# A change to a kernel

A Trainium2 kernel in Tile. Each change is traced through the code before it is run; then its result is given, and at the end why.

## The inputs

From the reference program:

~~~python
D_MODEL = 1024
BATCH = 1
SEQ = 1024
DEPTH = 2
N_A_LAYERS = DEPTH // 2
N_B_LAYERS = DEPTH - N_A_LAYERS
GDN_HEADS = 8
GDN_DK = 128
GDN_DV = 128
GDN_KDIM = GDN_HEADS * GDN_DK
GDN_VDIM = GDN_HEADS * GDN_DV
QKV_DIM = 2 * GDN_KDIM + GDN_VDIM
GDN_PROJ_DIM = QKV_DIM + GDN_VDIM + 2 * GDN_HEADS
CONV_WIDTH = 4
CHUNK = 64
SB_HEADS = 8
SB_DH = D_MODEL // SB_HEADS
SB_DIM = SB_HEADS * SB_DH
Q_BLOCK = 128
D_FF = -(-8 * D_MODEL // (3 * 256)) * 256
EPS = 1e-6
kernel_name = "yoco_gated_deltanet_stick_breaking"
_drawn_inputs = setup_inputs
def setup_inputs(seed: int = 0) -> dict:
    key = jax.random.key(seed)
    ks = jax.random.split(key, 17)
    f32 = jnp.float32
    def dense(k, shape, fan_in, scale=1.0):
        return jax.random.normal(k, shape, f32) * (scale * fan_in ** -0.5)
    def gain(k, shape):
        return 1.0 + 0.02 * jax.random.normal(k, shape, f32)
    out_scale = (2 * DEPTH) ** -0.5
    x = jax.random.normal(ks[0], (BATCH, SEQ, D_MODEL), f32)
    attn_norm = gain(ks[1], (DEPTH, D_MODEL))
    ffn_norm = gain(ks[2], (DEPTH, D_MODEL))
    gdn_w_in = dense(ks[3], (N_A_LAYERS, D_MODEL, GDN_PROJ_DIM), D_MODEL)
    gdn_conv_w = jax.random.normal(ks[4], (N_A_LAYERS, CONV_WIDTH, QKV_DIM), f32) * CONV_WIDTH ** -0.5
    gdn_a_log = jnp.log(jax.random.uniform(ks[5], (N_A_LAYERS, GDN_HEADS), f32, 1.0, 16.0))
    dt = jnp.exp(jax.random.uniform(ks[6], (N_A_LAYERS, GDN_HEADS), f32,
                                    math.log(1e-3), math.log(1e-1)))
    gdn_dt_bias = dt + jnp.log(-jnp.expm1(-dt))
    gdn_o_gain = gain(ks[7], (N_A_LAYERS, GDN_DV))
    gdn_w_out = dense(ks[8], (N_A_LAYERS, GDN_VDIM, D_MODEL), GDN_VDIM, out_scale)
    kv_norm = gain(ks[9], (D_MODEL,))
    w_kv = dense(ks[10], (D_MODEL, 2 * SB_DIM), D_MODEL)
    k_gain = gain(ks[11], (SB_DH,))
    sb_w_q = dense(ks[12], (N_B_LAYERS, D_MODEL, SB_DIM), D_MODEL)
    sb_q_gain = gain(ks[13], (N_B_LAYERS, SB_DH))
    sb_w_out = dense(ks[14], (N_B_LAYERS, SB_DIM, D_MODEL), SB_DIM, out_scale)
    ffn_w_gu = dense(ks[15], (DEPTH, D_MODEL, 2 * D_FF), D_MODEL)
    ffn_w_down = dense(ks[16], (DEPTH, D_FF, D_MODEL), D_FF, out_scale)
    return {"x": x, "attn_norm": attn_norm, "ffn_norm": ffn_norm,
            "gdn_w_in": gdn_w_in, "gdn_conv_w": gdn_conv_w, "gdn_a_log": gdn_a_log,
            "gdn_dt_bias": gdn_dt_bias, "gdn_o_gain": gdn_o_gain, "gdn_w_out": gdn_w_out,
            "kv_norm": kv_norm, "w_kv": w_kv, "k_gain": k_gain,
            "sb_w_q": sb_w_q, "sb_q_gain": sb_q_gain, "sb_w_out": sb_w_out,
            "ffn_w_gu": ffn_w_gu, "ffn_w_down": ffn_w_down}
def setup_inputs(seed=0):
    import zlib
    import numpy as np
    out = dict(_drawn_inputs(seed))
    spreads = {}
    factors = {'attn_norm': 5.203,
     'ffn_norm': 4.965,
     'gdn_o_gain': 8.0,
     'kv_norm': 23.269,
     'k_gain': 22.451,
     'sb_q_gain': 22.782}
    for name, (base, spread) in spreads.items():
        noise = np.random.default_rng([zlib.crc32(name.encode()), seed]).standard_normal(out[name].shape)
        drawn = base * np.exp(spread * noise) if base else spread * noise
        out[name] = __import__('jax').numpy.asarray(drawn.astype(out[name].dtype))
    for name, factor in factors.items():
        out[name] = (out[name] * factor).astype(out[name].dtype)
    return out
~~~

## The kernel

This version passes the check below. Parts that the changes do not touch are left out, as marked.

~~~python
from contextlib import ExitStack
import concourse.bass as bass
import concourse.tile as tile
from concourse import mybir
from concourse.masks import make_identity
from concourse._compat import with_exitstack
F32 = mybir.dt.float32
F32R = mybir.dt.float32r
U8 = mybir.dt.uint8
AF = mybir.ActivationFunctionType
ALU = mybir.AluOpType
AX = mybir.AxisListType
PSUM = bass.MemoryType.PSUM
DRAM = bass.MemoryType.DRAM
P = 128
# ... lines 16 to 38 left out
):
    nc = tc.nc
    act, dve, pool, pe, sp = nc.scalar, nc.vector, nc.gpsimd, nc.tensor, nc.sync
    x2, out2 = x[0], out[0]
    S, D = x2.shape
    NT = S // P
    KT = D // P
    H = gdn_a_log.shape[1]
    CW = gdn_conv_w.shape[1]
    NU = gdn_conv_w.shape[2] // P
    FF = ffn_w_down.shape[1]
    NF = FF // P
    HB = S // 2
    NTH = NT // 2
    DK = P
    def pool_(name, bufs=1, space=None):
# ... lines 55 to 57 left out
    main = pool_("main")
    pu = pool_("pu", 3, PSUM)
    pi = pool_("pi", 5, PSUM)
    dpool = pool_("dpool", 1, DRAM)
    def u_tile():
        return pu.tile([P, HB], F32, tag="u", name="ups")
    def i_tile(shape=(P, 4, P)):
        return pi.tile(list(shape), F32, tag="i", name="ips")
    def n_tile(shape=(P, S)):
        return main.tile(list(shape), F32, tag="n", name="n", bufs=4)
    def x_tile(dt=F32R):
        return main.tile([P, HB], dt, tag="x", name="x", bufs=4 * KT)
    def bc(ap, n=P):
        return ap.unsqueeze(2).broadcast_to([ap.shape[0], ap.shape[1], n])
    ident = cpool.tile([P, P], F32, name="ident")
# ... lines 73 to 79 left out
    def split(raw, tag, bufs, shape=None, where=None):
        shape = list(raw.shape) if shape is None else shape
        where = main if where is None else where
        hi = where.tile(shape, F32R, tag=tag, name=tag + "h", bufs=bufs)
        lo = where.tile(shape, F32R, tag=tag, name=tag + "l", bufs=bufs)
        act.copy(hi, raw)
        dve.tensor_tensor(lo, raw, hi, op=ALU.subtract)
        return hi, lo
    def raw_tile(shape):
        return main.tile(shape, F32, tag="raw", name="raw", bufs=3)
    def col_raw(w2, c0):
        raw = raw_tile([P, KT, P])
        sp.dma_start(raw, w2[:, c0 : c0 + P].rearrange("(kt p) c -> p kt c", p=P))
        return raw
    def col_unit(w2, c0, gain=None):
        raw = col_raw(w2, c0)
        if gain is not None:
            for k in range(0, KT, 2):
                ks = slice(k, k + 2)
                pool.tensor_tensor(raw[:, ks], raw[:, ks], bc(gain[:, ks]), op=ALU.mult)
        return split(raw, "w", 4)
    def row_unit(w2, r, tag, bufs, where):
        raw = raw_tile([P, D])
        sp.dma_start(raw, w2[r * P : (r + 1) * P, :])
        return split(raw, tag, bufs, where=where)
    def proj_steps(xT, w, take, m=P):
        for hf in range(2):
            yield from proj_half(xT, w, take, hf, m)
    def proj_half(xT, w, take, hf, m=P):
        wh, wl = w
        o = u_tile()[:m]
        for kt in range(KT):
# ... lines 112 to 118 left out
    def proj_two_steps(norm, pairs):
        for hf in range(2):
            if hf == 1:
                norm.half()
            for w, take, *m in pairs:
                yield from proj_half(norm.xT, w, take, hf, *m)
    class Lookahead:
        def __init__(self, units, load, ahead=2):
            self.todo, self.load, self.ready = list(units), load, []
            self.fill(ahead)
        def fill(self, n):
            while len(self.ready) < n and self.todo:
                self.ready.append(self.load(self.todo.pop(0)))
        def get(self):
            w = self.ready.pop(0)
            self.fill(1)
            return w
    def run(gen):
        for _ in gen:
            pass
    def proj(*args, **kw):
        run(proj_steps(*args, **kw))
# ... lines 141 to 157 left out
    class Norm:
        def __init__(self, gain, odd_act=True):
            self.gain, self.odd_act, self.xT, self.hn, self.todo = gain, odd_act, [], [], []
        def tile(self, ht):
            n = n_tile()
            ss = main.tile([P, 1], F32, tag="nss", name="nss", bufs=4)
            act.activation(n, ht, AF.Square, scale=float(D) ** -0.5, accum_out=ss)
            (pool if self.odd_act else dve).tensor_scalar(ss, ss, EPS, None, op0=ALU.add)
            power = pool.tensor_tensor(ss, ss, mhalf[:, 0:1], op=ALU.pow)
            if self.odd_act and len(self.hn) % 2:
                act.activation(n, ht, AF.Copy, scale=ss)
            else:
                self.behind = (power, dve.tensor_scalar(n, ht, ss, None, op0=ALU.mult))
            self.hn.append(n)
        def half(self, n=KT):
            if not self.todo:
                self.xT.append([])
                self.todo, self.hn = [(self.hn, kt) for kt in range(KT)], []
            for hn, kt in self.todo[:n]:
                ps = i_tile()
                for j in range(NTH):
                    pe.transpose(ps[:, j, :], hn[j][:, kt * P : (kt + 1) * P], ident)
                xh, xl = x_tile(), x_tile()
                psf = ps.rearrange("p a b -> p (a b)")
                if self.gain is None:
                    act.copy(xh, psf)
                    dve.tensor_tensor(xl, psf, xh, op=ALU.subtract)
                else:
                    g = self.gain[:, kt : kt + 1]
                    act.activation(xh, psf, AF.Copy, scale=g)
                    dve.scalar_tensor_tensor(xl, psf, g, xh, op0=ALU.mult, op1=ALU.subtract)
                self.xT[-1].append((xh, xl))
            self.todo = self.todo[n:]
        def row(self, t, nh, ht):
            if nh == 1:
                self.tile(ht)
            k = (MIXER_ROWS if self.gain is not None else FFN_ROWS).get(2 * t + nh, 0)
            if k:
                self.half(k)
    def down_steps(hid, w, put):
        n = len(hid)
        for t in range(NT):
            hf, c = divmod(t, NTH)
            sl = slice(c * P, (c + 1) * P)
            for nh in range(2):
                ns = slice(nh * HB, (nh + 1) * HB)
                ps = u_tile()
                for i in range(n):
                    ah, al = hid[i][hf]
                    wh, wl = w[i]
                    pe.matmul(ps, ah[:, sl], wh[:, ns], start=i == 0, stop=False)
                    pe.matmul(ps, ah[:, sl], wl[:, ns], start=False, stop=False)
                    pe.matmul(ps, al[:, sl], wh[:, ns], start=False, stop=i == n - 1)
                put(t, nh, ps)
                yield 642 * n
    def out_load(oT, hd, n=S):
        raw = raw_tile([P, S])
        sp.dma_start(raw[:, :n], oT[hd][:, :n])
        return raw
    def out_hid(oT, heads, raws=None, last=None):
        hid = [[] for _ in heads]
        if raws is None:
            raws = [out_load(oT, hd, S if last is None or hd != heads[-1] else HB) for hd in heads]
        for hf in range(2):
            for parts, raw in zip(hid, raws):
                src = raw[:, hf * HB : (hf + 1) * HB]
                if last is not None and hf == 1 and parts is hid[-1]:
                    src = last
                ah, al = x_tile(), x_tile()
                act.copy(ah, src)
                (dve, pool)[hf].tensor_tensor(al, src, ah, op=ALU.subtract)
# ... lines 229 to 235 stand in the diff
            for i, cost in enumerate(steps):
                yield cost
                if i == NT - 1:
                    out.append(fn(*args))
        return out, gen()
    def add_into(acc):
        fresh = not acc
        def put(t, nh, ps):
            if fresh:
                if nh == 0:
                    acc.append([])
                acc[t].append(x_tile(F32))
                act.copy(acc[t][nh], ps)
            else:
                dve.tensor_tensor(acc[t][nh], acc[t][nh], ps, op=ALU.add)
        return put
    def add_rows(acc, src):
        def put(t, nh, ps):
            add(t, nh, ps)
            if nh == 0:
                rows[0] = n_tile()
                sp.dma_start(rows[0][:, :D], src[t * P : (t + 1) * P, :])
            pool.tensor_tensor(acc[t][nh], acc[t][nh], rows[0][:, nh * HB : (nh + 1) * HB], op=ALU.add)
        add, rows = add_into(acc), [None]
        return put
    def final_put(acc, h, done):
        def put(t, nh, ps):
            hs = h[t][:, nh * HB : (nh + 1) * HB]
# ... lines 264 to 296 stand in the diff
        HALVES = {"et": 3, "kd": 3, "tmp": 3, "sz": 3, "tm": 1, "ot": 1}
        def half(tag):
            return gp.tile([P, 4, P], F32, tag=tag, name=tag, bufs=HALVES.get(tag, 2))
        def y_tile():
            return gp.tile([P, S], F32, tag="y", name="y", bufs=7)
        xs = [y_tile() for _ in range(NT)]
        def load_x(t):
            sp.dma_start(xs[t], x2[t * P : (t + 1) * P, :])
        load_x(0)
        NR1 = CW * NU
        vec1, vec2 = (half("gb")[:, 0, :] for _ in range(2))
        sp.dma_start(vec1[0:NR1], gdn_conv_w[0].rearrange("w (u p) -> (w u) p", p=P))
        rows2 = []
        for src in (attn_norm, ffn_norm, kv_norm, gdn_o_gain, k_gain, sb_q_gain):
            ap = src if len(src.shape) == 1 else src.rearrange("a b -> (a b)")
            rows2.append(ap.rearrange("(r p) -> r p", p=P))
        offs, r0 = [], 0
        for i, ap in enumerate(rows2):
            if i % 2 == 0:
                load_x(1 + i // 2)
            sp.dma_start(vec2[r0 : r0 + ap.shape[0]], ap)
            offs.append(r0)
            r0 += ap.shape[0]
        NR2 = r0
        wab = half("sz").rearrange("p a (b c) -> p (a b) c", c=64)
        dve.memset(wab, 0.0)
        wi = gdn_w_in[0]
        c_ab = 4 * H * P
        for k, c in ((0, 0), (1, 32)):
            sp.dma_start(wab[:, :, c : c + H],
                         wi[:, c_ab + k * H : c_ab + (k + 1) * H].rearrange("(kt p) c -> p kt c", p=P))
        al8 = gp.tile([64, 2], F32, name="al8")
        sp.dma_start(al8[32 : 32 + H, 0:1], gdn_a_log[0].unsqueeze(1))
        sp.dma_start(al8[32 : 32 + H, 1:2], gdn_dt_bias[0].unsqueeze(1))
        first = {"q": 0, "k": H, "v": 2 * H, "z": 3 * H}
        units = [(hd, n) for hd in range(H) for n in "kvqz"]
        raw0 = col_raw(wi, first["k"] * P)
        for t in range(NTH, NT):
            load_x(t)
        vps = i_tile((P, 2, P))
        pe.transpose(vps[:, 0, :NR1], vec1[0:NR1], ident[:NR1, :NR1])
        pe.transpose(vps[:, 1, :NR2], vec2[0:NR2], ident[:NR2, :NR2])
# ... lines 339 to 342 left out
        g_attn = [gain_cols(0, j, KT) for j in range(2)]
        g_ffn = [gain_cols(1, j, KT) for j in range(2)]
        g_kv = gain_cols(2, 0, KT)
        g_k = gain_cols(4, 0, 1)
        norm = Norm(g_attn[0], False)
        xT = norm.xT
        for t in range(NTH):
            norm.tile(xs[t])
        behind = norm.behind
# ... lines 352 to 362 left out
        for t in range(NTH, NT):
            norm.tile(xs[t])
# ... lines 365 to 375 left out
        BB = 16
# ... lines 377 to 394 left out
        rows = y_tile()[:64]
# ... lines 396 to 422 left out
        def small(tag, bufs=4):
# ... lines 424 to 445 left out
        def prep_k_steps(hd, hf):
# ... lines 447 to 485 left out
            for b in range(NB):
                src = adv[b * BB : (b + 1) * BB, :].rearrange("s x -> (s x)")
# ... lines 488 to 522 left out
        def scan_steps(hd, hf):
# ... lines 524 to 536 left out
            pairs = [(slice(b, b + 32), slice(b + 32, b + 64)) for b in (0, 64)]
# ... lines 538 to 555 left out
            lo, hi = slice(0, 64), slice(64, P)
# ... lines 557 to 607 left out
        pend, last_og = [], [None]
# ... lines 609 to 635 left out
        act.activation(sp2, sp2, AF.Exp, scale=-1.0)
# ... lines 637 to 639 left out
        dve.tensor_tensor_scan(rows[A8], cmask[A8], sp1[A8], 0.0, op0=ALU.mult, op1=ALU.add)
        sp.dma_start(gcd, rows[A8])
        cps = i_tile((P, NT, 64))
        for c in range(NT):
            pe.transpose(cps[:, c, :], rows[:, c * P : (c + 1) * P], ident[:64, :64])
        cols = half("kd").rearrange("p a (b c) -> p (a b) c", c=64)
        act.copy(cols, cps)
        beta, gc = cols[:, :, 0:H], cols[:, :, 32 : 32 + H]
        def col_tile(nm):
            return gp.tile([P, NT, H], F32, name=nm)
        gcc, nb, eg, ekd, egl = (col_tile(n) for n in ("gcc", "nb", "eg", "ekd", "egl"))
        dve.tensor_copy(gcc, gc)
        glps = i_tile((P, NT, H))
        pe.matmul(glps.rearrange("p a b -> p (a b)"), e127, gcc.rearrange("p a b -> p (a b)"), start=True, stop=True)
        act.activation(egl, glps, AF.Exp)
        dve.tensor_tensor(ekd, glps, gcc, op=ALU.subtract)
        act.activation(ekd, ekd, AF.Exp)
        dve.tensor_scalar(nb, beta, -1.0, None, op0=ALU.mult)
        act.activation(eg, gcc, AF.Exp)
        PREP, SCAN = 4200, 8000
        UNIT = 10272
        merge((prep_k_steps(0, 0), 3000), (unit_steps(2), 2 * UNIT))
        items = [(hd, hf) for hd in range(H) for hf in range(2)]
        def next_steps(k):
            if k < len(items):
                yield from prep_steps(*items[k])
            yield GAP
            if k + 1 < len(items):
                yield from prep_k_steps(*items[k + 1])
        merge((next_steps(0), PREP), (unit_steps(2), 2 * UNIT))
        groups = [(0, 1), (2, 3), (4, 5), (6, 7)]
        acc = []
        def filler():
            yield from unit_steps(len(units) - 1)
            w2 = gdn_w_out[0]
            ws = out_rows(w2, groups[0][:1])
            raws = [out_load(oT0, hd) for hd in groups[0]]
            yield from unit_steps(1)
            hid = out_hid(oT0, groups[0], raws)
            ws += out_rows(w2, groups[0][1:])
            for i in range(3):
                steps = down_steps(hid, ws, add_rows(acc, x2) if i == 2 else add_into(acc))
                if i < 2:
                    out, steps = with_next(steps, out_hid, oT0, groups[i + 1])
                yield from steps
                if i < 2:
                    hid, ws = out[0], out_rows(w2, groups[i + 1])
        fill = filler()
        def late():
            yield 2000
            yield gated_out()
        for k, it in enumerate(items):
            streams = [(scan_steps(*it), SCAN), (part(fill, 2 * UNIT), 2 * UNIT)]
            if k + 1 < len(items):
                streams.append((next_steps(k + 1), PREP))
            else:
                streams.append((late(), 4 * UNIT))
            merge(*streams)
# ... lines 698 to 721 stand in the diff
        tc.keep_in_program_order(act.preload_act_table_set("natural_log_exp_and_others"))
        def sb_tile(tag, nm):
            return ap_.tile([P, S], F32R, tag=tag, name=nm, bufs=4 if tag != "v" else 3)
        posts, clock = [], [0]
        POST, SCALE, BACK = 3000, 2000, 3000
        def post(delay, fn, *args):
            posts.append((clock[0] + delay, fn, args))
            posts.sort(key=lambda p: p[0])
        def with_posts(gen):
            for cost in gen:
                clock[0] += cost
                yield cost
                while posts and posts[0][0] <= clock[0]:
                    _, fn, args = posts.pop(0)
                    yield fn(*args)
        def flush():
            while posts:
                _, fn, args = posts.pop(0)
                fn(*args)
        def transpose_half(f, hf):
            tps = i_tile()
            for j in range(4):
                pe.transpose(tps[:, j, :], f[:, hf * HB + j * P : hf * HB + (j + 1) * P], ident)
            return tps
        def row_norm(s_, tps):
            sq = main.tile([P, 4, P], F32, tag="og", name="sq")
            act.activation(sq, tps, AF.Square, scale=float(P) ** -0.5)
            dve.tensor_reduce(s_, sq, axis=AX.X, op=ALU.add)
            pool.tensor_scalar(s_, s_, EPS, None, op0=ALU.add)
            pool.tensor_tensor(s_, s_, mhalf, op=ALU.pow)
        def z_tile(tag):
            return ap_.tile([P, S], F32, tag=tag, name=tag, bufs=3 if tag == "z" else 2)
        def f_tile(hd):
            return z_tile("z") if hd == 0 else n_tile()
        def q_take(hd):
            hi, lo = sb_tile("q", "qh"), sb_tile("q", "ql")
            ss = ap_.tile([P, NT], F32, tag="ssq", name="ssq", bufs=2)
            f = f_tile(hd)
            def norm(hf):
                row_norm(ss[:, 4 * hf : 4 * hf + 4], transpose_half(f, hf))
                return 436
            def take(hf, sl, ps):
                act.copy(f[:, sl], ps)
                act.activation(hi[:, sl], ps, AF.Copy, scale=g_q)
                dve.scalar_tensor_tensor(lo[:, sl], ps, g_q, hi[:, sl], op0=ALU.mult, op1=ALU.subtract)
                post(POST, norm, hf)
            qkv[hd, "q"] = (hi, lo, ss)
            return take
        def k_take(hd):
            f = f_tile(hd)
            hi, lo = sb_tile("k", "kh"), sb_tile("k", "kl")
            qkv[hd, "k"] = (hi, lo)
            def norm(hf):
                tps = transpose_half(f, hf)
                ss = ap_.tile([P, 4], F32, tag="ss", name="ss", bufs=4)
                row_norm(ss, tps)
                post(SCALE, scale, hf, tps, ss)
                return 436
            def scale(hf, tps, ss):
# ... lines 781 to 784 left out
            def back(hf):
                hs = slice(hf * HB, (hf + 1) * HB)
# ... lines 787 to 794 left out
        def v_take(hd):
            f = n_tile()
            hi, lo = sb_tile("v", "vh"), sb_tile("v", "vl")
            qkv[hd, "v"] = (hi, lo)
            def rows(hf):
                hs = slice(hf * HB, (hf + 1) * HB)
                tf = transpose_half(f, hf).rearrange("p a b -> p (a b)")
                act.copy(hi[:, hs], tf)
                dve.tensor_tensor(lo[:, hs], tf, hi[:, hs], op=ALU.subtract)
                return 436
# ... lines 805 to 881 left out
        def sb_order():
            blocks = [(hd, tb) for hd in range(H) for tb in range(NT)]
            n = len(blocks)
            for k in range(n + 3):
                at_ = blocks[min(k, n - 1)][0]
                later = sb_weights(*blocks[k - 1]) if 1 <= k < n + 1 else iter(())
                yield at_, sb_logs(*blocks[k], later) if k < n else later
                if 2 <= k < n + 2:
                    yield at_, sb_transpose(*blocks[k - 2])
                if k >= 3 and blocks[k - 3][1] % 2:
                    hd, tb = blocks[k - 3]
                    yield at_, sb_values(hd, tb // 2)
        order = list(sb_order())
        def sb_steps(hd):
            while order and order[0][0] == hd:
                yield from order.pop(0)[1]
        src = {"q": (sb_w_q[0], 0, g_attn[1]), "k": (w_kv, 0, g_kv), "v": (w_kv, H, g_kv)}
        units = [(hd, n) for hd in range(H) for n in "kqv"]
        la1 = Lookahead(units, lambda u: col_unit(src[u[1]][0], (src[u[1]][1] + u[0]) * P, src[u[1]][2]))
        def qkv_steps(hd):
            yield from with_posts(head_all(hd))
        def head_all(hd):
            takes = [k_take, q_take, v_take]
            if hd == 0:
                yield from proj_two_steps(norm1, [(la1.ready.pop(0), takes.pop(0)(hd)) for _ in range(2)])
                la1.fill(2)
            for take in takes:
                last = hd == H - 1 and take is takes[-1]
                for i, cost in enumerate(proj_steps(xT, la1.get(), take(hd))):
                    yield cost
                    if last and i in (1, KT + 1):
                        next(fill)
        ATT, QKV = 24000, 35000
        groups = [(0, 1), (2, 3), (4, 5), (6, 7)]
        acc = []
        def tail():
            g0, g1 = groups[:2]
            w2 = sb_w_out[0]
            raws = [out_load(oT1, hd) for hd in g0]
            ws = out_rows(w2, g0[:1])
            yield 0
            hid = out_hid(oT1, g0, raws)
            ws += out_rows(w2, g0[1:])
            yield 0
            ws1 = []
            def with_rows(steps):
                for i, cost in enumerate(steps):
                    yield cost
                    if i == 4:
                        ws1.extend(row_unit(w2, hd, tag, 4, ap_) for hd, tag in zip(g1, "kq"))
            out, steps = with_next(down_steps(hid, ws, add_into(acc)), out_hid, oT1, g1)
            yield from with_rows(steps)
            yield from down_steps(out[0], ws1, add_rows(acc, hsp))
        fill = tail()
        run(qkv_steps(0))
        flush()
        for hd in range(H):
            if hd + 1 < H:
                merge((sb_steps(hd), ATT), (qkv_steps(hd + 1), QKV))
# ... lines 941 to 950 stand in the diff
        'gdn_w_out', 'kv_norm', 'w_kv', 'k_gain', 'sb_w_q', 'sb_q_gain', 'sb_w_out', 'ffn_w_gu', 'ffn_w_down']
_OUTS = [((1, 1024, 1024), 'float32')]
def kernel(**inputs):
    import numpy as _np
    import concourse.bacc as _bacc
    import concourse.tile as _tile
    from concourse import mybir as _mybir
    from concourse.bass_utils import run_bass_kernel_spmd as _run
    nc = _bacc.Bacc("TRN2", target_bir_lowering=False, num_devices=1)
    arrays, args = {}, []
    for name in _INS:
        a = _np.ascontiguousarray(inputs[name])
        arrays[f"in_{name}_dram"] = a
        args.append(nc.dram_tensor(f"in_{name}_dram", a.shape, _mybir.dt.from_np(a.dtype), kind="ExternalInput").ap())
    for i, (shape, dtype) in enumerate(_OUTS):
        dt = _mybir.dt.from_np(_np.dtype(dtype))
        args.append(nc.dram_tensor(f"out_{i}_dram", shape, dt, kind="ExternalOutput").ap())
    with _tile.TileContext(nc) as tc:
        yoco_kernel(tc, *args)
    r = _run(nc, [arrays], core_ids=[0])
    got = tuple(r.results[0][f"out_{i}_dram"] for i in range(len(_OUTS)))
    return got[0]
~~~

## The check

Each version is built for the chip and then run in the instruction-level simulator with its race detector on. The run must end, and the outputs must be finite and agree with the reference within bounds. A version can fail by a data race, a semaphore race, a deadlock, NaN or inf, wrong values, a read of memory that it has not written, or a refusal by the build. The simulator fills memory that was never written with NaN and refuses most reads of bytes that still belong to an earlier tile. Tile gives a tile its slot at its first write; tiles of one tag take their slots in the order in which the code first writes them, while other ready work may be reordered; a deadlock over slots is found when the kernel is built. The race detector takes semaphore waits and drains, with what follows from them, as order. Queue order serves between TensorE's matmuls and transposes, except in the row-tile case below; on another engine it does not order a compute instruction's write after an earlier compute instruction's read, whatever the distance. It also counts as data races, when nothing orders them, two engines on one PSUM bank and 32-partition quadrant, reads included; two matmuls from different row tiles of one tiling mode into one bank and quadrant; and two Pool instructions in which different Q7 cores both read or both write the same 16 partitions, the cores being counted from each operand's start partition. A wait on an engine's compute instruction covers its earlier compute instructions. Most reads of SBUF or PSUM bytes last written under another tensor's name are refused, padding included.

## Change 1, to the kernel above

~~~diff
--- before.py
+++ after.py
@@ -229,7 +229,7 @@
                 parts.append((ah, al))
         return hid
     def out_rows(w2, heads, hp=None):
-        return [row_unit(w2, hd, "w", 4, main) if hp is None else row_unit(w2, hd, "wd", 8, hp) for hd in heads]
+        return [row_unit(w2, hd, "w", 4, main) if hp is None else row_unit(w2, hd, "W", NW, hp) for hd in heads]
     def with_next(steps, fn, *args):
         out = []
         def gen():
@@ -264,33 +264,373 @@
             dve.tensor_tensor(hs, hs if acc is None else acc[t][nh], ps, op=ALU.add)
             done(t, nh, h[t])
         return put
-    def ffn(h, norm, w_gu, w_down, hp, done):
-        f = 0
-        while f < NF:
-            n = 2 if (NF - f) % 3 else 3
-            hid = []
-            for i in range(f, f + n):
-                sg = n_tile()
-                parts = []
-                def gate(hf, sl, ps):
-                    act.activation(sg[:, sl], ps, AF.Silu)
-                def up(hf, sl, ps):
-                    s = sg[:, sl]
-                    dve.tensor_tensor(s, s, ps, op=ALU.mult)
-                    ah = hp.tile([P, HB], F32R, tag="hid", name="hidh", bufs=16)
-                    al = hp.tile([P, HB], F32R, tag="hid", name="hidl", bufs=16)
-                    act.copy(ah, s)
-                    dve.tensor_tensor(al, s, ah, op=ALU.subtract)
-                    parts.append((ah, al))
-                if i == 0:
-                    run(proj_two_steps(norm, [(col_unit(w_gu, 0), gate), (col_unit(w_gu, FF), up)]))
+    NW = 8
+    NX2 = 24
+    class Rows:
+        def __init__(self, hp):
+            self.hp, self.t = hp, {}
+        def __getitem__(self, t):
+            if t not in self.t:
+                self.t[t] = self.hp.tile([P, D], F32, tag="W", name="h", bufs=NW)
+            return self.t[t]
+    def keep_rows(norm, dst):
+        def done(t, nh, ht):
+            if nh == 1:
+                sp.dma_start(dst[t * P : (t + 1) * P, :], ht)
+            norm.row(t, nh, ht)
+        return done
+    class PairNorm(Norm):
+        def __init__(self, gain, hp):
+            super().__init__(gain)
+            self.hp = hp
+            self.X = {n: [None] * 4 for n in ("11", "21", "T1", "T2", "T3", "T4", "22")}
+            self.raw, self.nhalf = {}, 0
+        def x2(self, dt=F32R):
+            return self.hp.tile([P, HB], dt, tag="x2", name="x2", bufs=NX2)
+        def columns(self, hn, kt):
+            ps = i_tile()
+            for j in range(NTH):
+                pe.transpose(ps[:, j, :], hn[j][:, kt * P : (kt + 1) * P], ident)
+            return ps.rearrange("p a b -> p (a b)")
+        def parts(self, name, j, src, tile_=None):
+            tile_ = x_tile if tile_ is None else tile_
+            hi, lo = tile_(), tile_()
+            act.copy(hi, src)
+            dve.tensor_tensor(lo, src, hi, op=ALU.subtract)
+            self.X[name][j] = (hi, lo)
+        def half(self, n=KT):
+            if self.nhalf == 0:
+                if not self.todo:
+                    self.todo, self.hn = [(self.hn, kt) for kt in range(KT)], []
+                for hn, kt in self.todo[:n]:
+                    ps = self.columns(hn, kt)
+                    r = self.x2(F32)
+                    act.activation(r, ps, AF.Copy, scale=self.gain[:, kt : kt + 1])
+                    self.raw[kt] = r
+                    self.parts(("11", "21")[kt // 4], kt % 4, r, self.x2)
+                self.todo = self.todo[n:]
+                if not self.todo:
+                    self.nhalf = 1
+                return
+            hn, self.hn = self.hn, []
+            rr, tt = [], []
+            for j in range(4):
+                r = self.hp.tile([P, 2, HB], F32, tag="W", name="r2", bufs=NW)
+                act.activation(r[:, 0], self.columns(hn, j), AF.Copy, scale=self.gain[:, j : j + 1])
+                act.activation(r[:, 1], self.columns(hn, 4 + j), AF.Copy, scale=self.gain[:, 4 + j : 5 + j])
+                t1, t2 = x_tile(F32), x_tile(F32)
+                dve.tensor_tensor(t1, r[:, 0], self.raw[j], op=ALU.subtract)
+                dve.tensor_tensor(t2, r[:, 1], t1, op=ALU.subtract)
+                self.parts("T2", j, t2)
+                rr.append(r)
+                tt.append((t1, t2))
+            for j in range(4):
+                self.parts("T1", j, tt[j][0])
+            for j in range(4):
+                pool.tensor_tensor(rr[j][:, 0], rr[j][:, 1], rr[j][:, 0], op=ALU.subtract)
+                self.parts("T3", j, rr[j][:, 0])
+            for j in range(4):
+                t2 = tt[j][1]
+                pool.tensor_tensor(t2, self.raw[4 + j], t2, op=ALU.subtract)
+                self.parts("T4", j, t2, self.x2 if j % 2 else x_tile)
+            for j in range(4):
+                self.parts("22", j, rr[j][:, 1], self.x2 if j % 2 else x_tile)
+    class Wino:
+        ORDER = (1, 2, -4, 6, -3, 5, 7)
+        def __init__(self, items):
+            self.items, self.bank = items, {}
+        def step(self, i, p):
+            it = self.items(i)
+            key, start = {1: ("B", True), 6: ("B", False), 7: ("B", False), 4: ("B", False),
+                          2: ("A", True), 5: ("C", True), 3: ("C", False)}[p]
+            if start:
+                self.bank[i, key] = i_tile((P, HB)) if key == "B" else u_tile()
+            ps = self.bank[i, key]
+            it.products(p, ps, start, p in (2, 3, 4))
+            {1: it.e1, 2: it.c11, 6: it.u2, 5: it.p5, 7: lambda q: it.u3(q, self.bank[i, "C"]),
+             4: it.c21, 3: it.c12}[p](ps)
+        def order(self, n, first=()):
+            seq = list(first)
+            for i in range(2 if first else 0, n):
+                for p in self.ORDER:
+                    if p > 0:
+                        seq.append((i, p))
+                    elif i > 0:
+                        seq.append((i - 1, -p))
+            return seq + [(n - 1, 3), (n - 1, 4)]
+    def triple(ps, a, b, start, stop):
+        (ah, al), (bh, bl) = a, b
+        pe.matmul(ps, ah, bh, start=start, stop=False, skip_group_check=True)
+        pe.matmul(ps, ah, bl, start=False, stop=False, skip_group_check=True)
+        pe.matmul(ps, al, bh, start=False, stop=stop, skip_group_check=True)
+    def ffn(norm, rows, w_gu, w_down, hp, done, after=None):
+        X = norm.X
+        NPAIR = NF // 2
+        def w4(dt=F32R, where=None):
+            if where is None:
+                return hp.tile([P, 2, 4, P], dt, tag="W", name="w", bufs=NW)
+            return where.tile([P, 2, 4, P], dt, tag="w", name="w", bufs=4)
+        def ev():
+            return hp.tile([P, HB], F32, tag="ev", name="ev", bufs=5)
+        def parts(src, dst):
+            hi, lo = dst(), dst()
+            act.copy(hi, src)
+            dve.tensor_tensor(lo, src, hi, op=ALU.subtract)
+            return hi, lo
+        hid = {}
+        hsum = [dpool.tile([4, P, 7, P], F32, name="hsum") for _ in range(NPAIR)]
+        class Unit:
+            XN = {1: "11", 2: "21", 3: "22", 4: "T4", 5: "T1", 6: "T2", 7: "T3"}
+            def __init__(self, i):
+                self.i, self.w, self.sg = i, {}, None
+            def load(self):
+                self.g = col_raw(w_gu, self.i * P)
+                self.u = col_raw(w_gu, FF + self.i * P)
+            def prep(self):
+                g = self.g.rearrange("p (a b) c -> p a b c", a=2)
+                u = self.u.rearrange("p (a b) c -> p a b c", a=2)
+                hi, lo = parts(g, lambda: w4(F32R, main))
+                self.w[1], self.w[2] = (hi[:, 0], lo[:, 0]), (hi[:, 1], lo[:, 1])
+                yield
+                s = w4(F32)
+                pool.tensor_tensor(s[:, 0], u[:, 0], u[:, 1], op=ALU.add)
+                pool.tensor_tensor(s[:, 1], s[:, 0], g[:, 0], op=ALU.subtract)
+                hi, lo = parts(s, w4)
+                self.w[5], self.w[6] = (hi[:, 0], lo[:, 0]), (hi[:, 1], lo[:, 1])
+                yield
+                r = w4(F32)
+                pool.tensor_tensor(r[:, 0], g[:, 0], u[:, 0], op=ALU.subtract)
+                pool.tensor_tensor(r[:, 1], g[:, 1], s[:, 1], op=ALU.subtract)
+                hi, lo = parts(r, w4)
+                self.w[7], self.w[3] = (hi[:, 0], lo[:, 0]), (hi[:, 1], lo[:, 1])
+                yield
+                self.w[4] = parts(u[:, 1], lambda: hp.tile([P, 4, P], F32R, tag="a22", name="a22", bufs=2))
+                yield
+            def products(self, p, ps, start, stop):
+                wh, wl = self.w[p]
+                x = X[self.XN[p]]
+                for j in range(4):
+                    triple(ps, (wh[:, j], wl[:, j]), x[j], start and j == 0, stop and j == 3)
+            def e1(self, ps):
+                self.t1 = ev()
+                act.copy(self.t1, ps)
+            def c11(self, ps):
+                self.sg = n_tile()
+                s = self.sg[:, 0:HB]
+                dve.tensor_tensor(s, self.t1, ps, op=ALU.add)
+                act.activation(s, s, AF.Silu)
+            def u2(self, ps):
+                self.t2 = ev()
+                act.copy(self.t2, ps)
+            def p5(self, ps):
+                pass
+            def u3(self, ps, c):
+                self.t3 = ev()
+                act.copy(self.t3, ps)
+                dve.tensor_tensor(self.t3, self.t3, c, op=ALU.add)
+            def c21(self, ps):
+                s = self.sg[:, 0:HB]
+                dve.tensor_tensor(s, s, ps, op=ALU.mult)
+            def c12(self, ps):
+                s = self.sg[:, HB:S]
+                dve.tensor_tensor(s, self.t2, ps, op=ALU.add)
+                act.activation(s, s, AF.Silu)
+                pool.tensor_tensor(s, s, self.t3, op=ALU.mult)
+                hid[self.i] = self.sg
+        def sums(q):
+            v = [hid.pop(2 * q + k)[:, :S].rearrange("p (c b x) -> p c b x", b=2, x=P) for k in range(2)]
+            dst = hsum[q]
+            def put(k, src):
+                sp.dma_start(dst[:, :, k, :].rearrange("c p x -> p c x"), src)
+            put(0, v[0][:, :, 0])
+            put(1, v[1][:, :, 0])
+            put(5, v[1][:, :, 1])
+            s = w4(F32)
+            pool.tensor_tensor(s[:, 0], v[0][:, :, 1], v[1][:, :, 1], op=ALU.add)
+            pool.tensor_tensor(s[:, 1], s[:, 0], v[0][:, :, 0], op=ALU.subtract)
+            put(2, s[:, 1])
+            put(3, s[:, 0])
+            yield
+            r = w4(F32)
+            pool.tensor_tensor(r[:, 0], v[0][:, :, 0], v[0][:, :, 1], op=ALU.subtract)
+            pool.tensor_tensor(r[:, 1], v[1][:, :, 0], s[:, 1], op=ALU.subtract)
+            put(4, r[:, 0])
+            put(6, r[:, 1])
+            yield
+        units = {}
+        def unit(i):
+            return units[i]
+        def ahead():
+            for i in range(1, NF):
+                if i + 1 < NF:
+                    units[i + 1] = Unit(i + 1)
+                    units[i + 1].load()
+                if i > 1:
+                    yield
+                    if i > 3 and i % 2 == 0:
+                        yield from sums(i // 2 - 2)
+                    else:
+                        yield
+                        yield
+                yield from units[i].prep()
+            yield from sums(NPAIR - 2)
+        gs = [list(range(NPAIR % 2))] if NPAIR % 2 else []
+        gs += [[q, q + 1] for q in range(NPAIR % 2, NPAIR, 2)]
+        KS = {1: 0, 2: 1, 6: 2, 5: 3, 7: 4, 4: 5, 3: 6}
+        h = Rows(hp)
+        wd = [{} for _ in gs]
+        hs = {}
+        def wd_tiles(gi):
+            k = [0]
+            def get():
+                n, k[0] = k[0], k[0] + 1
+                if (len(gs) - 1 - gi) % 2 == 0:
+                    own = not 16 <= n < 20
                 else:
-                    proj(norm.xT, col_unit(w_gu, i * P), gate)
-                    proj(norm.xT, col_unit(w_gu, FF + i * P), up)
-                hid.append(parts)
-            ws = [row_unit(w_down, i, "wd", 8, hp) for i in range(f, f + n)]
-            f += n
-            run(down_steps(hid, ws, final_put(None, h, done if f == NF else lambda t, nh, ht: None)))
+                    own = n >= 20
+                if own:
+                    return hp.tile([P, HB], F32R, tag="x2", name="wd", bufs=NX2)
+                return x_tile()
+            return get
+        def down_prep(gi):
+            get = wd_tiles(gi)
+            pairs = []
+            for q in gs[gi]:
+                r = [raw_tile([P, 2, HB]) for _ in range(2)]
+                for k in range(2):
+                    sp.dma_start(r[k].rearrange("p a b -> p (a b)"), w_down[(2 * q + k) * P : (2 * q + k + 1) * P, :])
+                pairs.append((q, r))
+                t1, t2 = ev(), ev()
+                pool.tensor_tensor(t1, r[0][:, 1], r[0][:, 0], op=ALU.subtract)
+                pool.tensor_tensor(t2, r[1][:, 1], t1, op=ALU.subtract)
+                w = wd[gi][q] = {}
+                w[1] = parts(r[0][:, 0], get)
+                yield
+                w[2] = parts(r[1][:, 0], get)
+                w[6] = parts(t2, get)
+                yield
+                t3, t4 = ev(), ev()
+                pool.tensor_tensor(t3, r[1][:, 1], r[0][:, 1], op=ALU.subtract)
+                pool.tensor_tensor(t4, r[1][:, 0], t2, op=ALU.subtract)
+                w[5] = parts(t1, get)
+                w[7] = parts(t3, get)
+                yield
+                w[4] = parts(t4, get)
+                w[3] = parts(r[1][:, 1], get)
+                yield
+        def hid_load(gi, c):
+            n, last = len(gs[gi]), gi == len(gs) - 1
+            out = []
+            for a, b in ((0, 4), (4, 7)):
+                raw = (raw_tile([P, 2, 4, P]) if last else n_tile((P, 2, 4, P)))[:, :n, : b - a]
+                for k, q in enumerate(gs[gi]):
+                    sp.dma_start(raw[:, k], hsum[q][c][:, a:b, :])
+                if a == 0:
+                    hi, lo = parts(raw, lambda: w4(F32R, main)[:, :n])
+                    out += [(hi[:, :, k], lo[:, :, k]) for k in range(4)]
+                else:
+                    for m in range(0, b - a, 2):
+                        e = min(2, b - a - m)
+                        hi, lo = parts(raw[:, :, m : m + e],
+                                       lambda: x_tile().rearrange("p (a b c) -> p a b c", a=2, b=2)[:, :n, :e])
+                        out += [(hi[:, :, k], lo[:, :, k]) for k in range(e)]
+            hs[gi, c] = out
+        class Block:
+            def __init__(self, gi, c):
+                self.gi, self.c = gi, c
+            def products(self, p, ps, start, stop):
+                ah, al = hs[self.gi, self.c][KS[p]]
+                g = gs[self.gi]
+                for k, q in enumerate(g):
+                    triple(ps, (ah[:, k], al[:, k]), wd[self.gi][q][p], start and k == 0, stop and k == len(g) - 1)
+            def rows(self, odd, nh):
+                t = 2 * self.c + odd
+                return t, h[t][:, nh * HB : (nh + 1) * HB]
+            def via(self, ps, *to):
+                e = hp.tile([P, HB], F32, tag="a22", name="e", bufs=2)
+                act.copy(e, ps)
+                for odd, nh in to:
+                    _, d = self.rows(odd, nh)
+                    pool.tensor_tensor(d, d, e, op=ALU.add)
+            def into(self, ps, odd, nh, last=True):
+                t, d = self.rows(odd, nh)
+                dve.tensor_tensor(d, d, ps, op=ALU.add)
+                if self.gi == len(gs) - 1 and last:
+                    finish(t, nh)
+            def e1(self, ps):
+                if self.gi == 0:
+                    for t in (2 * self.c, 2 * self.c + 1):
+                        sp.dma_start(h[t], rows[t * P : (t + 1) * P, :])
+                self.via(ps, (0, 0))
+            def c11(self, ps):
+                self.into(ps, 0, 0)
+            def u2(self, ps):
+                self.via(ps, (0, 1))
+            def p5(self, ps):
+                self.into(ps, 1, 1, False)
+            def u3(self, ps, c):
+                self.via(ps, (1, 1))
+                if self.gi == len(gs) - 1:
+                    finish(2 * self.c + 1, 1)
+            def c21(self, ps):
+                self.into(ps, 1, 0)
+            def c12(self, ps):
+                self.into(ps, 0, 1)
+        got = {}
+        def finish(t, nh):
+            got[t] = got.get(t, 0) + 1
+            if after is None:
+                done(t, nh, h[t])
+            elif got[t] == 2:
+                done(t, 1, h[t])
+                after.tile(h[t])
+        blocks = {}
+        def block(i):
+            if i not in blocks:
+                blocks[i] = Block(*divmod(i, 4))
+            return blocks[i]
+        def down_ahead():
+            for gi in range(len(gs)):
+                for c in range(4):
+                    k = 4 * gi + c + 1
+                    if k < 4 * len(gs):
+                        hid_load(*divmod(k, 4))
+                    yield
+                    if gi + 1 < len(gs) and c >= 2:
+                        if c == 2:
+                            nxt = down_prep(gi + 1)
+                        for _ in range(5):
+                            next(nxt, None)
+                            yield
+                    else:
+                        for _ in range(5):
+                            yield
+                    yield
+        for i in range(2):
+            units[i] = Unit(i)
+            units[i].load()
+        run(units[0].prep())
+        pieces = ahead()
+        wino = Wino(unit)
+        first = [(0, 1), (0, 2), None, (0, 6), (0, 5), (0, 7), (1, 1), (1, 2), (0, 4), (1, 6), (0, 3), (1, 5), (1, 7)]
+        for k, s in enumerate(wino.order(NF, first)):
+            if s is None:
+                norm.half()
+                continue
+            wino.step(*s)
+            next(pieces, None)
+        run(pieces)
+        run(sums(NPAIR - 1))
+        run(down_prep(0))
+        hid_load(0, 0)
+        pieces = down_ahead()
+        wino = Wino(block)
+        for k, s in enumerate(wino.order(4 * len(gs))):
+            wino.step(*s)
+            next(pieces, None)
+            if after is not None and k >= 7 * (4 * len(gs) - 2) + 5 and len(after.xT) == 0 or \
+                    after is not None and after.todo:
+                after.half(1)
     oT0 = dpool.tile([H, P, S], F32, name="oT0")
     gcd = dpool.tile([H, S], F32, name="gcd")
     with tc.tile_pool(name="gdn", bufs=1) as gp:
@@ -698,24 +1038,23 @@
         run(part(fill, 4500))
         gated_out()
     def mixer_tail(groups, oT, w2, acc, hp, done, before=(), last=None):
-        h = [hp.tile([P, D], F32, tag="h", name="h", bufs=NT) for _ in range(NT)]
+        h = Rows(hp)
         for g in groups:
             final = g is groups[-1]
             hid, ws = out_hid(oT, g, None, last if final else None), out_rows(w2, g, hp)
             run(before)
             before = down_steps(hid, ws, final_put(acc, h, done) if final else add_into(acc))
         run(before)
-        return h
     hsp = dpool.tile([S, D], F32, name="hsp")
+    hmid = dpool.tile([S, D], F32, name="hmid")
     with tc.tile_pool(name="ffn0", bufs=1) as hp:
-        norm = Norm(g_ffn[0])
-        h = mixer_tail(groups[3:], oT0, gdn_w_out[0], acc, hp, norm.row, fill, last_og[0])
+        norm = PairNorm(g_ffn[0], hp)
+        mixer_tail(groups[3:], oT0, gdn_w_out[0], acc, hp, keep_rows(norm, hmid), fill, last_og[0])
         norm1 = Norm(None)
         def spill(t, nh, ht):
             if nh == 1:
                 sp.dma_start(hsp[t * P : (t + 1) * P, :], ht)
-            norm1.row(t, nh, ht)
-        ffn(h, norm, ffn_w_gu[0], ffn_w_down[0], hp, spill)
+        ffn(norm, hmid, ffn_w_gu[0], ffn_w_down[0], hp, spill, norm1)
         xT = norm1.xT
     oT1 = dpool.tile([H, P, S], F32, name="oT1")
     with tc.tile_pool(name="sba", bufs=1) as ap_:
@@ -941,10 +1280,11 @@
             else:
                 flush()
                 merge((sb_steps(hd), ATT), (part(fill, 3 * UNIT), 3 * UNIT))
+    hmid1 = dpool.tile([S, D], F32, name="hmid1")
     with tc.tile_pool(name="ffn1", bufs=1) as hp:
-        norm = Norm(g_ffn[1])
-        h = mixer_tail(groups[2:], oT1, sb_w_out[0], acc, hp, norm.row, fill)
-        ffn(h, norm, ffn_w_gu[1], ffn_w_down[1], hp,
+        norm = PairNorm(g_ffn[1], hp)
+        mixer_tail(groups[2:], oT1, sb_w_out[0], acc, hp, keep_rows(norm, hmid1), fill)
+        ffn(norm, hmid1, ffn_w_gu[1], ffn_w_down[1], hp,
             lambda t, nh, ht: sp.dma_start(out2[t * P : (t + 1) * P, nh * HB : (nh + 1) * HB],
                                            ht[:, nh * HB : (nh + 1) * HB]))
 _INS = ['x', 'attn_norm', 'ffn_norm', 'gdn_w_in', 'gdn_conv_w', 'gdn_a_log', 'gdn_dt_bias', 'gdn_o_gain',
~~~

### Trace

1. The diff, hunk by hunk.
 - `out_rows`: the hp-pool tag "wd" becomes "W" with `NW` = 8 buffers.
 - Old `ffn` out. New: `Rows` (lazy h tiles, tag "W"), `keep_rows` (DMA to `dst`), `PairNorm` (tags "x2" with 24, "x", "W"), `Wino` (banks from `i_tile`/`u_tile`), `triple`, and a new `ffn` (tags "W", "w", "ev" 5, "a22" 2, DRAM `hsum`).
 - `mixer_tail` uses `Rows` and returns nothing; `hmid` and `hmid1` are new DRAM tensors; both callers use `PairNorm`; the first passes `norm1` as `after`.

2. Numbers. D_FF is 11*256 = 2816, so NF = 22, NPAIR = 11, and `gs` is [0],[1,2],…,[9,10]: 6 groups. The hp pool holds W 8*4 + x2 24*2 + ev 5*2 + a22 2*2 = 94 KiB. The old one held h 32 + wd 32 + hid 32 = 96 KiB. Space does not grow.

3. Is the seven-product algebra right? With A11,A12 the gate halves over k, A21,A22 the up halves, `s[:,0]` = S1, `s[:,1]` = S1-A11 = S2, `r[:,0]` = A11-A21 = S3, `r[:,1]` = A12-S2 = S4. In `PairNorm`, t1 = B12-B11, t2 = B22-t1, T3 = B22-B12, and T4 is `raw[4+j] - t2`, the negated T4. Bank B holds P1, then +P6 (U2), +P7 (U3), +P4 (C21, correct with that sign). Bank C holds P5, then +P3; `c12` adds t2 = U2, giving C12; `u3` adds U3 and P5, giving C22. The algebra holds, and the down side repeats it with `KS` matching the `put` indices.

4. Partial sums are read by `e1`, `u2`, `u3` between matmuls of an open group. The Trainium skill's PSUM page says a synchronised read in the middle of an accumulation group is allowed. Each bank holds one group, so `start=True` clears no other group's bits. Live `u` tiles are at most A(i), C(i-1), C(i): three, which fits `pu`.

5. Tag "x2" in the first half: raw 8 plus hi/lo 16 = 24 = `NX2`. In the second half "x" gets t1,t2 (8), T2 (8), T1 (8), T3 (8) = 32 = 4*KT; then T4 for even j takes 4 slots from released t1 tiles, and "22" for even j takes 4 from released t2 tiles. The x2 tiles for odd j take 8 slots of the released raws. These counts close exactly.

6. Tag "W" in the mixer. For ffn0, `out_rows` holds 2 heads * 2 = 4 slots, leaving 4 for h rows, each freed after its norm tile and its DMA to `hmid`. For ffn1, two groups hold 8 while the first group's `down_steps` runs; that group's 4 free before the first h write in `final_put`. `MIXER_ROWS` is left out, so the split of half-norm pieces is not visible; the old `Norm` also needed all of its first half before projecting.

7. Tag "raw" has 3 buffers; units 0 and 1 load four tiles before `run(units[0].prep())`. The fourth load, u1, waits until one of g0, u0 and g1 is freed. The readers of g0 and u0 are in unit 0's prep, which needs only g0 and u0. Unit 2's loads wait on unit 0 and 1 prep, which do not need unit 2. No cycle there.

8. Tag "W" at the start of gate/up. Unit 0's prep runs to its end: s, hi, lo, r, hi, lo. Both s and r are temporary, freed once `parts` has read them (s also after `r[:,1]`). Four stay live: hi/lo for `w[5],w[6]` and hi/lo for `w[7],w[3]`. They are read by the matmuls of (0,6), (0,5), (0,7), (0,3).
 The loop then walks `first = [(0, 1), (0, 2), None, (0, 6), …]`.
 - k=0: `wino.step(0,1)`, then `next(pieces)`. In `ahead()`, i=1 loads unit 2, skips the `if i > 1` block, and enters `units[1].prep()` to its first yield. That piece writes tag "w" in main (unit 0's 2 + unit 1's 2 = 4 of 4).
 - k=1: `wino.step(0,2)`, then `next(pieces)`: unit 1's second piece runs `s = w4(F32)` and `hi, lo = parts(s, w4)`. Three more "W" tiles are written.
 - k=2: `None`, so `norm.half()`.
 Live "W" now: unit 0's 4, unit 1's hi and lo, and unit 1's s, which still has a reader in the third piece (`pool.tensor_tensor(r[:, 1], g[:, 1], s[:, 1], …)`). That is 7 of 8.

9. What does `norm.half()` ask of "W"? `nhalf` is 1 by then, since (0,1) and (0,2) need the "11" and "21" tiles of the completed first half. It writes `r = self.hp.tile([P, 2, HB], F32, tag="W", name="r2", bufs=NW)` for j = 0..3 and keeps each in `rr`. All four are read again in the T3 loop, and `rr[j][:, 1]` in the "22" loop, both after the j loop. So no r2 is released before the last r2 is needed: T3 and 22 for j=0 can be done early, but that frees at most r2[0], whatever comes next must be tested.

10. Can r2[0] free early by reordering? Its readers are t1, t2, the T3 subtraction, T3 parts and "22" parts. These write "x" tiles in code order: T3 for j=0 comes after T2 and T1 for j=3. T2 for j=3 reads t2[3], which reads r2[3]. Tiles of tag "x" are first written in code order, so T3's parts for j=0 must follow t1/t2 of j=3, which need r2[3]. Thus r2[0] is not freed before r2[3] exists. The claim in step 9 stands without the early release.

11. Can other slots free? Needed: 4; free: 1.
 - Unit 0's w5/w6 pair: (0,6) reads `X["T2"][j]` for all four j, (0,5) reads T1 for all j; j=3 of each needs r2[3].
 - Unit 0's w7/w3 pair: (0,7) reads T3 and (0,3) reads "22", j=3 again from r2[3].
 - Unit 1's hi/lo: (1,6) and (1,5) read the same X tiles.
 - Unit 1's s: its last reader writes unit 1's r tile, itself a "W" tile first written after the four r2 tiles in code order.
 So r2[0] takes the eighth slot, and r2[1] waits for a slot whose release waits for r2[3]. This cycle depends on no engine timing. Even with s released, six would be held and two r2 would fit.

12. A later place, briefly: in the down phase ORDER puts -4 before -3. For block 20, `c21` finishes row 1 (its other half came in `u3`) before `c12` finishes row 0, so `after.tile` appends rows 1,0,3,2 to `norm1.hn`. `Norm.half` places `hn[j]` in column j, so layer B would see swapped 128-token blocks: wrong values, had the run got there.

13. Weighing: step 12 is a value fault that appears only on execution. Step 11 is a slot cycle on tag "W", certain on every schedule, and found while the kernel is being built, so it is met first. The forecast is that the build stops with a deadlock in the first `ffn`, at the second-half `r2` tiles.

Verdict before the run: it deadlocks (chance of passing: 3 in 100).

### Result

The version deadlocked.

~~~text
DeadlockException: Deadlock detected!
Tile n_7727 (needed by I-7728, InstTensorTensor from kernel.py::420) is waiting for a slot of tag 'n' (without tag= or offset=, a tile's tag is its name) of pool 'main' (bufs=4); all of that tag's slots are held by n_7506, n_7552, n_7598, n_7644.
Tile raw_7708 (needed by I-7709, InstDMACopy from kernel.py::92) is waiting for a slot of tag 'raw' (without tag= or offset=, a tile's tag is its name) of pool 'main' (bufs=3); all of that tag's slots are held by raw_7665, raw_7667, raw_7706.
Tile a22_7927 (needed by I-7929, InstTensorCopy from kernel.py::377) is waiting for a slot of tag 'a22' (without tag= or offset=, a tile's tag is its name) of pool 'ffn0' (bufs=2); all of that tag's slots are held by a22_7687, a22_7688.
Tile r2_7758 (needed by I-7764, InstActivation from kernel.py::319) is waiting for a slot of tag 'W' of pool 'ffn0' (bufs=8); all of that tag's slots are held by r2_7737, w_7676, w_7677, w_7683, w_7684, w_7730, w_7733, w_7734.
Tile ips_7801 (needed by I-7802, InstMatmult from kernel.py::293) is waiting for a slot of tag 'i' of pool 'pi' (bufs=5); all of that tag's slots are held by ips_7691, ips_7759, ips_7765, ips_7780, ips_7786.
If the tiles on a line above must be live at the same time, raise bufs= for their tag or give some of them another tag.
  line 1308, in kernel: with _tile.TileContext(nc) as tc:
~~~

## Trying a fix

Step 11 found it: r2_7758 waits on tag W behind r2_7737, unit 0's w_7676, w_7677, w_7683, w_7684 and unit 1's w_7730, w_7733, w_7734. Also mended: step 12's row order; the eleven hsum tiles, which shared one name in dpool, bufs 1, get names of their own.

~~~diff
--- before.py
+++ after.py
@@ -337,5 +337,5 @@
                 self.parts("22", j, rr[j][:, 1], self.x2 if j % 2 else x_tile)
     class Wino:
-        ORDER = (1, 2, -4, 6, -3, 5, 7)
+        ORDER = (1, 2, -3, 6, -4, 5, 7)
         def __init__(self, items):
             self.items, self.bank = items, {}
@@ -379,5 +379,5 @@
             return hi, lo
         hid = {}
-        hsum = [dpool.tile([4, P, 7, P], F32, name="hsum") for _ in range(NPAIR)]
+        hsum = [dpool.tile([4, P, 7, P], F32, name=f"hsum{q}") for q in range(NPAIR)]
         class Unit:
             XN = {1: "11", 2: "21", 3: "22", 4: "T4", 5: "T1", 6: "T2", 7: "T3"}
@@ -619,5 +619,6 @@
                 continue
             wino.step(*s)
-            next(pieces, None)
+            if k != 1:
+                next(pieces, None)
         run(pieces)
         run(sums(NPAIR - 1))
~~~

Skipping one piece at k=1 leaves four W tiles of unit 0 beside four r2: exactly 8. Unit 2's last piece still precedes (2,1). Product 3 before 4 finishes even rows first, with banks B and C still complete. No SBUF is added. The remaining risk is a later slot cycle or an unseen line, such as MIXER_ROWS. Chance of passing: 77 in 100.

The patched version passed the check.

The run confirms that the cycle on `W` is gone; the patched version was not run on a chip. It cures the fault by keeping unit 1's second prep piece behind the half; that piece's `W` tiles no longer come ahead of the half's in code order. Giving `r2` a tag of its own with four buffers would by the code end the wait at the same place, but its 16 KiB do not fit in SBUF beside the other tags; it was not tried. The `ORDER` and `hsum` hunks were not tested alone: no run showed a wait on `hsum`.

## Why change 1 failed

The rule that decides the case is the checker's: tiles of one tag are first written in code order, so tiles that must be alive together need free slots whose holders do not wait for the last of them. The arithmetic is the code's: 4 + 3 + 4 = 11 against `NW = 8`. Before the change, the only SBUF tiles that `Norm.half` wrote were of tag `x`, while the split weights of the old `ffn` had the tags `w` and `wd`.

On a chip. The build stops while the instructions are being ordered, so no program exists and nothing reaches a chip.

The trace in hindsight. The forecast was right, and for the real cause. Steps 8 to 11 decided it. One false clause, in step 9: "T3 and 22 for j=0 can be done early". They cannot, because their `x` tiles follow those of j=3 in code order; step 10 corrects it. The other recounted figures hold: 94 against 96 KiB, 6 groups, 32 `x` and 24 `x2` tiles. Step 6 left `MIXER_ROWS` open, as it is not printed. Step 12's row order 1,0,3,2 follows from the code, but no run showed it; in the patched version product 3 comes before product 4, so even rows reach `after.tile` first. The message's `n` line was no cycle of its own: the patched version still writes unit 0's `sg` ahead of the half in code order, and it passed.

To carry over. When a change lets prefetch pieces and a stage that holds several tiles at once share one tag, add up the tag's live tiles at the point where the stage starts and those that the stage holds at once. If the sum exceeds the tag's buffers, check that enough holders can be released before the stage's last tile is written.
